# Hybrid block: windowed attention with sinks, gated linear recurrence, squared-ReLU feed-forward

A Trainium2 kernel in Tile, and a series of changes to it. Each change is traced through the code, then its result is given.

The kernel normalises and transposes the input in four column blocks into `u`, and projects keys, values, queries and recurrence inputs, with both operands split into a high and a low F32R part so that each of these products is a sum of three matmuls. Attention runs over `NPAIR` head pairs and two halves, while `next_fill` projects most of the remaining chunks at deferred priority beside it. The recurrence, the output projection and the feed-forward follow, using TensorE for products, ScalarE for table functions and copies, and VectorE and GpSimd for the rest. Large tiles share slots by tag (`a`, `b`, `c`, `d`, `e`, `raw`, `ws`) and matmul results share two PSUM banks per tag. Data dependencies between tiles are tracked and given semaphores automatically; `behind` and `chained` add ordering edges on top of them.

## The inputs

The reference program's inputs, by name, type and shape:

~~~text
x: float32 [1, 1024, 1024]
meta_tokens: float32 [16, 1024]
g_pre_mix: float32 [1, 1024]
w_in: float32 [1, 1024, 1792]
conv_w: float32 [1, 4, 512]
conv_b: float32 [1, 512]
w_a: float32 [1, 8, 64, 64]
b_a: float32 [1, 512]
w_x: float32 [1, 8, 64, 64]
b_x: float32 [1, 512]
lru_lambda: float32 [1, 512]
attn_sinks: float32 [1, 8]
w_out: float32 [1, 1024, 1024]
g_post_mix: float32 [1, 1024]
g_pre_ffn: float32 [1, 1024]
w_ff1: float32 [1, 1024, 4096]
w_ff2: float32 [1, 4096, 1024]
g_post_ffn: float32 [1, 1024]
~~~

## The kernel

This version passes the check below. Parts that the changes do not touch are left out, as marked.

~~~python
import math
from contextlib import ExitStack, contextmanager
import concourse.bass as bass
import concourse.tile as tile
from concourse import mybir
from concourse.masks import make_identity
from concourse._compat import with_exitstack
F32 = mybir.dt.float32
F32R = mybir.dt.float32r
AF = mybir.ActivationFunctionType
ALU = mybir.AluOpType
PSUM = bass.MemoryType.PSUM
DRAM = bass.MemoryType.DRAM
P = 128
D = 1024
KC = D // P
T = 1024
NMETA = 16
TT = T + NMETA
HD = 64
NPAIR = 4
NLRU = 4
DFF = 4096
NFF = DFF // P
EPS = 1e-6
NEG = -1e30
FILL_LAG = 1000
Q_COL, K_COL, V_COL, X_COL, Y_COL = 0, 512, 640, 768, 1280
# ... lines 29 to 35 left out
):
# ... lines 37 to 39 left out
    const = ctx.enter_context(tc.tile_pool(name="const", bufs=1))
    small = ctx.enter_context(tc.tile_pool(name="small", bufs=4))
    slab = ctx.enter_context(tc.tile_pool(name="slab", bufs=1))
    ps = ctx.enter_context(tc.tile_pool(name="ps", bufs=2, space=PSUM))
    dpool = ctx.enter_context(tc.tile_pool(name="dpool", bufs=1, space=DRAM))
    bufs = {"raw": 2, "ws": 4, "a": 16, "b": 17, "c": 8, "d": 4, "e": 2}
    uid = [0]
    def slot(tag, shape, dt=F32):
        uid[0] += 1
        return slab.tile(shape, dt, tag=tag, name=f"{tag}{uid[0]}", bufs=bufs[tag])
    def pair(tag, shape):
        return slot(tag, shape, F32R), slot(tag, shape, F32R)
    def bank(tag, shape=(P, 512)):
        uid[0] += 1
        return ps.tile(list(shape), F32, tag=tag, name=f"ps_{tag}{uid[0]}")
    def f32(ap):
        return ap.bitcast(F32)
    @contextmanager
    def deferred(n):
        tc.cur_priority += n
        yield
        tc.cur_priority -= n
    last_lut = [None]
    def lut(*args, **kwargs):
        ins = nc.scalar.activation(*args, **kwargs).ins
        if last_lut[0] is not None:
            tc.add_manual_dep(
                ins, last_lut[0],
                mybir.DependencyInfo(
                    mybir.DependencyClass.NoSync, mybir.DependencyReason.DATA
                ),
                reason="lut",
            )
        last_lut[0] = ins.name
        return ins
    def split(hi, lo, src, eng=None):
        if eng is None:
            nc.scalar.copy(hi, src)
        else:
            eng.tensor_copy(hi, src)
        low = nc.vector.tensor_tensor(lo, src, f32(hi), op=ALU.subtract).ins
        mark[0] = low.name
        return low
    mark = [None]
    def behind(name, *inss):
        for ins in inss:
            tc.add_manual_dep(
                ins, name,
                mybir.DependencyInfo(
                    mybir.DependencyClass.NoSync, mybir.DependencyReason.DATA
                ),
                reason="order",
            )
    def split_scaled(hi, lo, src, scale):
        high = nc.scalar.activation(hi, src, AF.Copy, scale=scale).ins
        low = nc.vector.scalar_tensor_tensor(
            lo, src, scale, f32(hi), op0=ALU.mult, op1=ALU.subtract
        ).ins
        return high, low
    def mm3(dst, lhs, rhs, start, stop):
        (lh, ll), (rh, rl) = lhs, rhs
        nc.tensor.matmul(dst, lh, rh, start=start, stop=False, skip_group_check=True)
        nc.tensor.matmul(dst, lh, rl, start=False, stop=False, skip_group_check=True)
        last_mm[0] = nc.tensor.matmul(
            dst, ll, rh, start=False, stop=stop, skip_group_check=True
        ).ins.name
    last_mm = [None]
    ident = const.tile([P, P], F32, name="ident")
    make_identity(nc, ident)
    meta_t = slot("d", [NMETA, D])
    nc.sync.dma_start(meta_t, meta_tokens)
    xt = []
    def load_x(i):
        t_ = slot("c", [P, D])
        nc.sync.dma_start(t_, x[i * P : (i + 1) * P, :])
        xt.append(t_)
    load_x(0)
    load_x(1)
    g_r = slot("e", [16, P])
    nc.sync.dma_start(g_r[0:8, :], g_pre_mix.rearrange("o (k p) -> (o k) p", p=P))
    nc.sync.dma_start(g_r[8:16, :], g_pre_ffn.rearrange("o (k p) -> (o k) p", p=P))
    gcol = const.tile([P, 16], F32, name="gcol")
    pg = bank("o")
    nc.tensor.transpose(pg[:, :16], g_r, ident[:16, :16])
    nc.vector.tensor_copy(gcol, pg[:, :16])
    g_mix_col, g_ffn_col = gcol[:, 0:8], gcol[:, 8:16]
    half_pow = const.tile([P, 1], F32, name="half_pow")
    nc.gpsimd.memset(half_pow, -0.5)
    def rstd_of(ssq_parts, n=P):
        ms = small.tile([P, 1], F32, name="ms", tag="ms")
        if len(ssq_parts) == 1:
            nc.gpsimd.tensor_scalar(ms[:n], ssq_parts[0], EPS, None, op0=ALU.add)
        else:
            nc.vector.scalar_tensor_tensor(
                ms[:n], ssq_parts[0], EPS, ssq_parts[1], op0=ALU.add, op1=ALU.add
            )
        rs = small.tile([P, 1], F32, name="rs", tag="rs")
        last_pow[0] = nc.gpsimd.tensor_tensor(
            rs[:n], ms[:n], half_pow[:n], op=ALU.pow
        ).ins.name
        return rs[:n]
    last_pow = [None]
    eps_col = const.tile([P, 1], F32, name="eps_col")
    def load_root(ins):
        nc.gpsimd.memset(eps_col, EPS)
        root = small.tile([P, 1], F32, name="root", tag="root")
        behind(ins.name, lut(root, eps_col, AF.Sqrt))
    def root_rstd(ssq, bias, n=P):
        sd = small.tile([P, 1], F32, name="sd", tag="sd")
        lut(sd[:n], ssq, AF.Sqrt, bias=bias)
        rs = small.tile([P, 1], F32, name="rs", tag="rs")
        nc.vector.reciprocal(rs[:n], sd[:n])
        return rs[:n]
    def load_cols(cols, tag="ws"):
        raw = slot("raw", [P, KC, P])
        o = 0
        for c0, n in cols:
            w, lo = c0
            nc.sync.dma_start(
                raw[:, :, o : o + n],
                w[:, lo : lo + n].rearrange("(k p) c -> p k c", p=P),
            )
            o += n
        hi, lo_ = pair(tag, [P, KC, P])
        split(hi, lo_, raw)
        return hi, lo_
    def w_q(j):
        return load_cols(
            [((w_in, Q_COL + HD * j), HD), ((w_in, Q_COL + HD * (j + 4)), HD)]
        )
    def w_x_chunk(c):
        return load_cols([((w_in, X_COL + P * c), P)])
    def w_y_chunk(c):
        return load_cols([((w_in, Y_COL + P * c), P)])
    u = [pair("a", [P, TT]) for _ in range(KC)]
    RMS_SC = 1.0 / math.sqrt(D)
    def norm_rows(src, n, link=False):
        xn = slot("d", [P, D])
        ssq = small.tile([P, 1], F32, name="ssq", tag="ssq")
        ins = nc.scalar.activation(
            xn[:n], src, AF.Square, scale=RMS_SC, accum_out=ssq[:n]
        ).ins
        if link:
            chained(0, ins)
        rs = rstd_of([ssq[:n]], n)
        ins = nc.vector.tensor_scalar(xn[:n], src, rs, None, op0=ALU.mult).ins
        if link:
            chained(1, ins)
        return xn
    def project(w, pieces, sink):
        wh, wl = w
        for t0, n in pieces:
            acc = bank("acc")
            for kc in range(KC):
                uh, ul = u[kc]
                mm3(
                    acc[:, :n], (wh[:, kc, :], wl[:, kc, :]),
                    (uh[:, t0 : t0 + n], ul[:, t0 : t0 + n]),
                    kc == 0, kc == KC - 1,
                )
            sink(acc[:, :n], t0, n)
    def part(acc, w, piece, k, last=2):
        t0, n = piece
        for kc in range(KC):
            last_mm[0] = nc.tensor.matmul(
                acc[:, :n], w[k // 2][:, kc, :], u[kc][k % 2][:, t0 : t0 + n],
                start=k == 0 and kc == 0, stop=k == last and kc == KC - 1,
                skip_group_check=True,
            ).ins.name
    ALL = [(0, 272), (272, 256), (528, 256), (784, 256)]
    REAL2 = [(16, 512), (528, 512)]
    khh = [slot("b", [P, T], F32R) for _ in range(2)]
    kl = [slot("b", [P, T], F32R) for _ in range(2)]
    HALF = (slice(0, HD), slice(HD, P))
    for h in range(2):
        nc.gpsimd.memset(f32(kl[h][HALF[1 - h]]), 0.0)
    zero = slot("ws", [P, 512])
    nc.vector.memset(zero, 0.0)
    km = const.tile([P, 4, P], F32R, name="km")
    vm = const.tile([P, 2, P], F32R, name="vm")
    nc.vector.tensor_copy(km.rearrange("p a b -> p (a b)"), zero)
    flip = [0]
    def normed(b):
        rows = [(meta_t, NMETA)] if b == 0 else []
        rows += [(xt[2 * b], P), (xt[2 * b + 1], P)]
        return [(norm_rows(s[:m], m), m) for s, m in rows]
    last = [None, None]
    def chained(e, ins):
        if last[e] is not None:
            behind(last[e], ins)
        last[e] = ins.name
    def high_w(raw, tag="ws"):
        hi, lo = pair(tag, [P, KC, P])
        chained(0, nc.scalar.copy(hi, raw).ins)
        return hi, lo
    def low_w(w, raw):
        chained(1, nc.vector.tensor_tensor(w[1], raw, f32(w[0]), op=ALU.subtract).ins)
    def transposed(b, xn, after=None):
        t0, n = ALL[b]
        for kc in range(KC):
            flip[0] += 1
            pt = bank(("pt", "o", "s")[flip[0] % 3])
            o = 0
            for s, m in xn:
                ins = nc.tensor.transpose(
                    pt[:, o : o + m], s[:m, kc * P : (kc + 1) * P], ident[:m, :m]
                )
                if after:
                    behind(after, ins.ins)
                o += m
            uh, ul = u[kc]
            high = split_scaled(
                uh[:, t0 : t0 + n], ul[:, t0 : t0 + n], pt[:, :n],
                g_mix_col[:, kc : kc + 1],
            )
            if b == 0:
                chained(0, high[0])
                chained(1, high[1])
    def fetch(cols, tag="raw"):
        raw = slot(tag, [P, KC, P])
        o = 0
        for lo, n in cols:
            nc.sync.dma_start(
                raw[:, :, o : o + n],
                w_in[:, lo : lo + n].rearrange("(k p) c -> p k c", p=P),
            )
            o += n
        return raw
    def split_w(raw, tag="ws"):
        hi, lo_ = pair(tag, [P, KC, P])
        split(hi, lo_, raw)
        return hi, lo_
    xn = normed(0)
    rk = fetch([(K_COL, P)])
    rv = fetch([(V_COL, P)])
    rq = fetch([(Q_COL, HD), (Q_COL + 4 * HD, HD)], "e")
    load_x(2)
    load_x(3)
    rx = fetch([(X_COL, P)], "e")
    for i in range(4, 8):
        load_x(i)
    wk = high_w(rk, "b")
    transposed(0, xn)
    low_w(wk, rk)
    wv = high_w(rv, "b")
    low_w(wv, rv)
    wq = high_w(rq)
    low_w(wq, rq)
    nsink = const.tile([P, 8], F32, name="nsink")
    nc.sync.dma_start(nsink, attn_sinks[0].partition_broadcast(P))
    prm_r = slot("d", [8, 512])
    nc.sync.dma_start(prm_r[0:4, :], conv_w[0])
    for i, src in ((4, conv_b), (7, lru_lambda)):
        nc.sync.dma_start(prm_r[i : i + 1, :], src)
    for i, src in enumerate((b_a, b_x)):
        for s in range(2):
            nc.sync.dma_start(
                prm_r[5 + s : 6 + s, :].rearrange("o (c t k) -> t o c k", t=2, k=HD)[i],
                src.rearrange("o (c t k) -> t o c k", t=2, k=HD)[s],
            )
    vk = [slot("b", [P, 8, P], F32R) for _ in range(2)]
    vt = slot("c", [P, TT])
    def high_k(hh, src):
        return [nc.scalar.copy(hh[h][HALF[h]], src[HALF[h]]).ins for h in range(2)]
    def low_k(hh, lo, src):
        return [
            nc.vector.tensor_tensor(
                lo[h][HALF[h]], src[HALF[h]], f32(hh[h][HALF[h]]), op=ALU.subtract
            ).ins
            for h in range(2)
        ]
    def sink_k(acc, t0, n):
        o = NMETA if t0 == 0 else 0
        c = slice(t0 + o - NMETA, t0 - NMETA + n)
        parts = [([khh[0][:, c], khh[1][:, c]], [kl[0][:, c], kl[1][:, c]], acc[:, o:])]
        if o:
            m, mk = slice(0, NMETA), slice(P - NMETA, P)
            parts.append(
                ([km[:, 0, mk], km[:, 1, mk]], [km[:, 2, mk], km[:, 3, mk]], acc[:, m])
            )
        ops = [[], []]
        for hh, lo, src in parts:
            ops[0] += high_k(hh, src)
        for hh, lo, src in parts:
            ops[1] += low_k(hh, lo, src)
        if o:
            for e in range(2):
                for ins in ops[e]:
                    chained(e, ins)
    def sink_v(acc, t0, n):
        ins = nc.scalar.copy(vt[:, t0 : t0 + n], acc).ins
        if t0 == 0:
            chained(0, ins)
    def new_q():
        q = pair("b", [P, T])
        def sink_q(acc, t0, n):
            c = slice(t0 - NMETA, t0 - NMETA + n)
            for h in range(2):
                r = HALF[h]
                nc.scalar.activation(q[h][r, c], acc[r], AF.Copy, scale=-(HD ** -0.5))
            for h in range(2):
                r, o = HALF[h], HALF[1 - h]
                nc.vector.scalar_tensor_tensor(
                    q[h][o, c], acc[r], -(HD ** -0.5), f32(q[h][r, c]),
                    op0=ALU.mult, op1=ALU.subtract,
                )
        return q, sink_q
    def new_x(tag="d"):
        xr = slot(tag, [P, TT])
        def sink_x(acc, t0, n):
            nc.scalar.copy(xr[:, t0 : t0 + n], acc)
        return xr, sink_x
    done = [None, None]
    q0, sink_q0 = new_q()
    xr0, sink_x0 = new_x("c")
    for b in range(4):
        if b:
            transposed(b, xn if b == 1 else normed(b), done[b])
        piece = ALL[b]
        if b == 0:
            acc = [bank("acc"), bank("acc")]
            for a, w in zip(acc, (wk, wv)):
                part(a, w, piece, 0)
                part(a, w, piece, 1)
            xn = [(norm_rows(xt[2], P, True), P)]
            part(acc[0], wk, piece, 2)
            sink_k(acc[0][:, : piece[1]], *piece)
            xn.append((norm_rows(xt[3], P, True), P))
            part(acc[1], wv, piece, 2)
            sink_v(acc[1][:, : piece[1]], *piece)
            wx = high_w(rx)
            low_w(wx, rx)
            for w, (t0, n), sink in ((wq, (16, 256), sink_q0), (wx, piece, sink_x0)):
                acc = bank("acc")
                for k in range(3):
                    part(acc, w, (t0, n), k)
                sink(acc[:, :n], t0, n)
            done.append(last_mm[0])
            continue
        project(wk, [piece], sink_k)
        project(wv, [piece], sink_v)
        project(wq, [piece], sink_q0)
        project(wx, [piece], sink_x0)
        done.append(last_mm[0])
    for h in range(2):
        r, o, m = HALF[h], HALF[1 - h], slice(P - NMETA, P)
        nc.gpsimd.dma_start(f32(khh[h][o]), f32(khh[h][r]))
        nc.gpsimd.dma_start(f32(km[o, h, m]), f32(km[r, h, m]))
    prm = const.tile([P, NLRU, 8], F32, name="prm")
    pp = bank("o")
    for c in range(NLRU):
        nc.tensor.transpose(
            pp[:, c * 8 : (c + 1) * 8], prm_r[:, c * P : (c + 1) * P], ident[:8, :8]
        )
    nc.vector.tensor_copy(prm.rearrange("p a b -> p (a b)"), pp[:, :32])
    nc.vector.tensor_scalar(nsink, nsink, -1.0, None, op0=ALU.mult)
    above = const.tile([P, P], F32, name="above")
    nc.gpsimd.memset(above, 1.0)
    nc.gpsimd.affine_select(
        out=above, in_=above, pattern=[[1, P]], compare_op=ALU.is_gt, fill=0.0, base=0,
        channel_multiplier=-1,
    )
    above_i = above.bitcast(mybir.dt.int32)
    far = const.tile([P, P - NMETA], F32, name="far")
    nc.gpsimd.memset(far, -NEG)
    lam = prm[:, :, 7]
    sm = [const.tile([P, NLRU], F32, name=f"sm{i}") for i in range(5)]
    base_e = const.tile([P, NLRU], F32, name="base_e")
# ... lines 408 to 422 left out
    m8sp = const.tile([P, NLRU], F32, name="m8sp")
    m4sp = const.tile([P, NLRU], F32, name="m4sp")
    nc.vector.tensor_scalar(m8sp, sv, -8.0, None, op0=ALU.mult)
    nc.vector.tensor_scalar(m4sp, sv, -4.0, None, op0=ALU.mult)
    def put_v(dst, src):
        for h in range(2):
            hi, lo = dst[h][..., HALF[h]], dst[h][..., HALF[1 - h]]
            split(hi, lo, src[..., HALF[h]])
    vmt = const.tile([P, P], F32, name="vmt")
# ... lines 432 to 443 left out
    def at_pair(cp):
        for half in range(2):
            at[half][cp] = pair("b", [P, 2, 512])
    def scores(j, half, q):
        sn = slot("c", [P, 2, 4, P + 1])
        negm = small.tile([P, 2, 4], F32, name="negm", tag="negm")
        den = small.tile([P, 2, 4], F32, name="den", tag="den")
        rden = small.tile([P, 2, 4], F32, name="rden", tag="rden")
        for h in range(2):
            nc.gpsimd.tensor_copy(
                sn[:, h, :, P], nsink[:, j + 4 * h : j + 4 * h + 1].to_broadcast([P, 4])
            )
        for h in range(2):
            for bp in range(2):
                sp_ = bank("s", (P, 2, 256))
                def qk(dst, b, hi, lo):
                    c = slice(b * P, (b + 1) * P)
                    nc.tensor.matmul(
                        dst, q[h][:, c], hi, start=True, stop=False,
                        skip_group_check=True,
                    )
                    nc.tensor.matmul(
                        dst, q[h][:, c], lo, start=False, stop=True,
                        skip_group_check=True,
                    )
                for i in range(2):
                    b = 4 * half + 2 * bp + i
                    if b == 0:
                        qk(sp_[:, i, 0:P], b, km[:, h, :], km[:, 2 + h, :])
                        qk(sp_[:, i, P:256], b, khh[h][:, 0:P], kl[h][:, 0:P])
                    else:
                        c = slice((b - 1) * P, (b + 1) * P)
                        qk(sp_[:, i, :], b, khh[h][:, c], kl[h][:, c])
                s_ = sn[:, h, 2 * bp : 2 * bp + 2, 0:P]
                nc.scalar.copy(s_, sp_[:, :, P:256])
                nc.vector.copy_predicated(
                    s_, above_i.rearrange("p (a b) -> p a b", a=1).to_broadcast([P, 2, P]),
                    sp_[:, :, 0:P],
                )
                if half == 0 and bp == 0:
                    w = slice(0, P - NMETA)
                    nc.vector.copy_predicated(sn[:, h, 0, w], above_i[:, w], far)
            nc.vector.tensor_reduce(
                negm[:, h, :], sn[:, h], axis=mybir.AxisListType.X, op=ALU.min
            )
            for k in range(4):
                lut(
                    sn[:, h, k, :], sn[:, h, k, :], AF.Exp, scale=-1.0,
                    bias=negm[:, h, k : k + 1], accum_out=den[:, h, k : k + 1],
                )
            nc.vector.reciprocal(rden[:, h, :], den[:, h, :])
# ... lines 495 to 499 left out
    def attend(j, half, sn):
# ... lines 501 to 516 left out
        for h in range(2):
            po = bank("o")
            def av(kb, oc, n, pc, first, last):
                v = vm[:, h, :] if kb == 0 else vk[h][:, kb - 1, :]
                for k, p_ in enumerate(pp[h]):
                    nc.tensor.matmul(
                        po[:, oc : oc + n], v, p_[:, pc : pc + n],
                        start=first and k == 0, stop=last and k == 1,
                        skip_group_check=True,
                    )
            kb0 = 4 * half
            av(kb0, 0, P, 0, True, False)
            for i in range(3):
                av(kb0 + 1 + i, i * P, 256, P + 256 * i, False, False)
            av(kb0 + 4, 3 * P, P, 7 * P, False, True)
            r, o = HALF[h], HALF[1 - h]
            whole = flat[r, 0:512]
            nc.scalar.copy(whole, po[o, :])
            nc.vector.tensor_tensor(whole, po[r, :], whole, op=ALU.add)
        ah, al = at[half][j // 2]
        split(ah[:, j % 2, :], al[:, j % 2, :], flat[:, 0:512])
    xc = [None] * NLRU
    def conv(c, xr, tag="d"):
        y = slot(tag, [P, TT])
        nc.vector.tensor_scalar(
            y, xr, prm[:, c, 3:4], prm[:, c, 4:5], op0=ALU.mult, op1=ALU.add
        )
        for k in (2, 1, 0):
            s = 3 - k
            nc.vector.scalar_tensor_tensor(
                y[:, s:], xr[:, : TT - s], prm[:, c, k : k + 1], y[:, s:],
                op0=ALU.mult, op1=ALU.add,
            )
        xc[c] = y
    ys, y_copies = [None] * NLRU, {}
    def fill_q(j):
        def run(w):
            q, sink = new_q()
            project(w, REAL2, sink)
            qs[j] = q
        return run
    def fill_x(c):
        def run(w):
            xr, sink = new_x()
            project(w, ALL, sink)
            conv(c, xr, "b" if c == 3 else "d")
        return run
    def fill_y(c):
        def run(w):
            y = slot("b" if c in (1, 2) else "d", [P, T])
            def sink(acc, t0, n):
                ins = nc.vector.tensor_copy(y[:, t0 - NMETA : t0 - NMETA + n], acc).ins
                y_copies.setdefault(c, ins.name)
            project(w, REAL2, sink)
            ys[c] = y
        return run
    qs = [q0] + [None] * 3
    conv(0, xr0)
    fills = []
    for kind, j in (("q", 1), ("x", 1), ("q", 2), ("x", 2), ("q", 3), ("x", 3)):
        if kind == "q":
            fills.append((lambda j=j: w_q(j), fill_q(j)))
        else:
            fills.append((lambda j=j: w_x_chunk(j), fill_x(j)))
    for c in range(NLRU):
        fills.append((lambda c=c: w_y_chunk(c), fill_y(c)))
    loaded = [fills[0][0]()]
    def next_fill():
        i = len(loaded) - 1
        if i + 1 < len(fills):
            loaded.append(fills[i + 1][0]())
        else:
            loaded.append(None)
        fills[i][1](loaded[i])
    prev = None
    for j in range(NPAIR):
        for half in range(2):
            if j % 2 == 0 and half == 0:
                at_pair(j // 2)
            gate_after = last_lut[0]
            sn = scores(j, half, qs[j])
            if True:
                with deferred(FILL_LAG):
                    next_fill()
            if prev is not None:
                attend(*prev)
            prev = (j, half, sn)
    attend(*prev)
    graw = slot("e", [P, NLRU, P])
    for i, w in enumerate((w_a, w_x)):
        for s in range(2):
            nc.sync.dma_start(
                graw[HALF[s], :, HD * i : HD * i + HD],
                w[0, s::2].rearrange("n c d -> c n d"),
            )
    gw = slot("e", [P, 2, NLRU, P], F32R)
    behind(gate_after, nc.scalar.copy(gw[:, 0], graw).ins)
    nc.vector.tensor_tensor(gw[:, 1], graw, f32(gw[:, 0]), op=ALU.subtract)
    rg = [None] * NLRU
    def gates(c):
        ch, cl = pair("b", [P, TT])
        split(ch, cl, xc[c])
        z = [slot("c", [P, TT]) for _ in range(2)]
        for t0, n in ((0, 348), (348, 348), (696, 344)):
            acc = []
            for s in range(2):
                flip[0] += 1
                acc.append(bank(("s", "pt", "o")[flip[0] % 3]))
            for k, (a, b) in enumerate(((0, ch), (0, cl), (1, ch))):
                for s in range(2):
                    nc.tensor.matmul(
                        acc[s][:, :n], gw[HALF[s], a, c, :], b[HALF[s], t0 : t0 + n],
                        start=k == 0, stop=k == 2, skip_group_check=True,
                    )
            for s in range(2):
                lut(
                    z[s][:, t0 : t0 + n], acc[s][:, :n], AF.Sigmoid,
                    bias=prm[:, c, 5 + s : 6 + s],
                )
        gi = f32(ch)
        for s in range(2):
            nc.gpsimd.dma_start(gi[HALF[s]], z[s][HALF[1]])
        nc.gpsimd.dma_start(z[0][HALF[1]], z[1][HALF[0]])
        rg[c] = *z, gi
    def scaled_x(c):
        return nc.vector.tensor_tensor(rg[c][1], rg[c][2], xc[c], op=ALU.mult).ins
    av = [None] * NLRU
    def decay(c):
        r = rg[c][0]
        av[c] = slot("b", [P, TT])
        lut(av[c], r, AF.Exp, scale=m8sp[:, c : c + 1])
        lut(r, r, AF.Tanh, scale=m4sp[:, c : c + 1])
    def recur(c):
        r, gi, _ = rg[c]
        lut(r, r, AF.Sqrt, scale=-1.0)
        nc.vector.scalar_tensor_tensor(r, av[c], 1.0, r, op0=ALU.add, op1=ALU.mult)
        nc.vector.tensor_tensor(gi, gi, r, op=ALU.mult)
        nc.vector.tensor_tensor_scan(r, av[c], gi, 0.0, op0=ALU.mult, op1=ALU.add)
    def rec_out(c, half, eng=None):
        o = 512 * half
        y, h = ys[c][:, o : o + 512], rg[c][0]
        nc.vector.tensor_tensor(y, y, h[:, NMETA + o : NMETA + o + 512], op=ALU.mult)
        ah, al = at[half][2 + c // 2]
        split(ah[:, c % 2, :], al[:, c % 2, :], y, eng)
    wo_raw = [None] * KC
    def load_wo(kc, tag):
        raw = slot(tag, [P, D])
        if kc < 4:
            nc.sync.dma_start(raw[0:HD, :], w_out[HD * kc : HD * kc + HD, :])
            o = HD * (kc + 4)
            nc.sync.dma_start(raw[HD:P, :], w_out[o : o + HD, :])
        else:
            nc.sync.dma_start(raw, w_out[P * kc : P * kc + P, :])
        wo_raw[kc] = raw
    wo = [None] * KC
    def split_wo(kc, tag, eng=None):
        wo[kc] = pair(tag, [P, D])
        split(wo[kc][0], wo[kc][1], wo_raw[kc], eng)
    for c in range(NLRU):
        gates(c)
    for c in range(2, NLRU):
        next_fill()
        for k in (0, 1) if c == 2 else (2, 3):
            behind(y_copies[2], scaled_x(k))
    for cs in ((0, 1), (2, 3)):
        for c in cs:
            decay(c)
        for c in cs:
            recur(c)
        if cs[0] == 0:
            load_wo(0, "raw")
            load_wo(1, "raw")
            load_wo(2, "d")
            load_wo(3, "raw")
            split_wo(0, "ws", nc.vector)
            for kc in range(1, 4):
                split_wo(kc, "a")
        at[0][2 + cs[0] // 2] = pair("b", [P, 2, 512])
        for c in cs:
            for half in range(2):
                y = ys[c][:, 512 * half : 512 * half + 512]
                lut(y, y, AF.Gelu_apprx_tanh)
        for c in cs:
            rec_out(c, 0, nc.vector if c == 1 else None)
        for kc in range(4 + cs[0], 6 + cs[0]):
            load_wo(kc, ("d", "raw")[kc % 2])
# ... lines 703 to 709 left out
    t4_dram = dpool.tile([P, 2, 4, 512], F32, name="t4_dram")
    u2f = [[None] * 4 for _ in range(2)]
    def out_mm(t, po, kcs):
        half, o = t // 4, (t % 4) * P
        s = slice(o, o + P)
        for n in range(2):
            c = slice(512 * n, 512 * n + 512)
            for kc in kcs:
                ah, al = at[half][kc // 2]
                mm3(
                    po[n], (ah[:, kc % 2, s], al[:, kc % 2, s]),
                    (wo[kc][0][:, c], wo[kc][1][:, c]), kc == 0, kc == KC - 1,
                )
    def out_banks(t):
        tag = ("pt", "o", "acc", "s", "pt", "acc", "s", "pt")[t]
        return [bank(tag), bank(tag)]
    def out_norm(t, po):
# ... lines 727 to 729 left out
        ssq = [small.tile([P, 1], F32, name=f"sq{n}", tag=f"sq{n}") for n in range(2)]
# ... lines 731 to 743 left out
        ssq2 = small.tile([P, 1], F32, name="ssq", tag="ssq")
# ... lines 745 to 747 left out
        return xr
    def u2_tiles(t, xn):
        half = t // 4
        if u2f[half][0] is None:
# ... lines 752 to 773 left out
    def w1_load(dst, b, p, a0, a1):
        c0 = 256 * p
        nc.sync.dma_start(dst, w1v[b][:, :, c0 + P * a0 : c0 + P * a1])
    def combine(dst, x0, x1, op):
        return nc.vector.tensor_tensor(dst, x0, x1, op=op).ins
    def operand(tiles):
        pairs = []
        for t_ in tiles:
            hi, lo = pair("b", [P, 2, 512])
            split(hi, lo, t_)
            pairs.append((hi, lo))
        return pairs
    def product(acc, w, op, first):
        wh, wl = w
        for kc in range(4):
            hh, ll = op[kc // 2]
            mm3(
                acc, (wh[:, kc, :], wl[:, kc, :]), (hh[:, kc % 2, :], ll[:, kc % 2, :]),
                first and kc == 0, kc == 3,
            )
    LO, HI = slice(0, P), slice(P, 2 * P)
    s_dram = dpool.tile([16, P, 4, 256], F32, name="s_dram")
# ... lines 796 to 819 left out
    def early(b, p0, hl):
        raw = slot("raw", [P, 2, 4, P])
        for k in range(2):
            w1_load(raw[:, k], b, p0 + k, 0, 1)
        split(*hl, raw)
        return {p0 + k: (hl[0][:, k], hl[1][:, k]) for k in range(2)}
    a11_early, a12_early = {}, {}
    def fetch_b(p):
        r1 = slot(("e", "raw")[p % 2], [P, 4, 256])
        nc.sync.dma_start(r1, s_dram[p])
        return r1
    def prep_b(p):
        hi, lo = pair("ws", [P, 4, 256])
        split(hi, lo, raw_b.pop(p))
        return (hi[:, :, HI], lo[:, :, HI]), (hi[:, :, LO], lo[:, :, LO])
    def fetch_c(p):
        r1 = slot(("e", "raw")[third.index(p) % 2], [P, 4, 256])
        w1_load(r1, 1, p, 0, 2)
        return r1
    def prep_c(p):
        r1 = raw_c.pop(p)
        hi, lo = pair("ws", [P, 4, 256])
        split(hi, lo, r1)
        return (hi[:, :, LO], lo[:, :, LO]), (hi[:, :, HI], lo[:, :, HI])
    fb = {k: [None] * 8 for k in ("11", "12", "21", "22")}
    FTAG = {
# ... lines 846 to 848 left out
    def block(k, p):
        q = p // 2
        if fb[k][q] is None:
            fb[k][q] = slot(FTAG[k][q], [P, 2, 512])
        return fb[k][q][:, p % 2, :]
    def activate(k, q):
        t_ = fb[k][q]
        nc.scalar.activation(t_, t_, AF.Relu)
        return nc.scalar.activation(t_, t_, AF.Square).ins
# ... lines 858 to 864 left out
    ESH = [P, 2, 4, P]
    def p1(p, w):
        ya[p] = bank(("acc", "s")[p // 2 % 2])
        product(ya[p], w, b11, True)
        nc.scalar.copy(block("11", p), ya[p])
    def p2(p, w):
        y2 = bank("pt")
        product(y2, w, b21, True)
        nc.vector.tensor_tensor(block("11", p), y2, block("11", p), op=ALU.add)
# ... lines 874 to 897 left out
    def t_sums(c):
        for i in range(2):
            combine(t3[i][:, :, c], u2f[1][2 + i][:, :, c], u2f[1][i][:, :, c], ALU.subtract)
            combine(t2[i][:, :, c], t3[i][:, :, c], u2f[0][i][:, :, c], ALU.add)
            hi, lo = ot2[i]
            split(hi[:, :, c], lo[:, :, c], t2[i][:, :, c])
# ... lines 904 to 917 left out
    def t_rest(k):
        i = k % 2
        if k < 2:
            behind(mark[0], combine(u2f[1][i], u2f[1][i], u2f[0][i], ALU.subtract))
        elif k < 4:
            behind(mark[0], combine(t2[i], u2f[0][2 + i], t2[i], ALU.subtract))
        else:
            hl = pair("a", [P, 2, 512])
            late = mark[0]
            behind(late, split(*hl, t2[i]))
            for n in range(2):
                nc.sync.dma_start(t4_dram[:, n, 2 * i : 2 * i + 2, :], f32(hl[n]))
# ... lines 930 to 949 left out
    def p5(p):
        yb[p] = bank(("pt", "o")[p % 2])
        product(yb[p], wb[p][0], ot1, True)
        nc.vector.tensor_tensor(block("22", p), yb[p], block("21", p), op=ALU.add)
# ... lines 954 to 975 left out
    def product_by_parts(acc, w, op):
        for k, (a, b) in enumerate(((0, 0), (1, 0), (0, 1))):
            for kc in range(4):
                nc.tensor.matmul(
                    acc, w[a][:, kc, :], op[kc // 2][b][:, kc % 2, :],
                    start=k == 0 and kc == 0, stop=k == 2 and kc == 3,
                    skip_group_check=True,
                )
    w2v = w_ff2.rearrange("(q s a p) (b c) -> q a b p s c", s=2, a=2, p=P, b=2)
    ADD, SUB = ALU.add, ALU.subtract
    PLAN = [
# ... lines 987 to 994 left out
    LASTW = [
# ... lines 996 to 998 left out
    def fetch_2(n):
# ... lines 1000 to 1012 left out
        return raws
    def prep_2(n, tag="ws"):
        i, q = steps[n]
        fx, wx, _ = PLAN[i]
# ... lines 1017 to 1060 left out
    COLS = (slice(0, 512), slice(512, 1024))
    def squares(sq, src, n):
        p_ = small.tile([P, 1], F32, name=f"sq{n}", tag=f"sq{n}")
        nc.scalar.activation(sq, src, AF.Square, scale=RMS_SC, accum_out=p_)
        return p_
    def finish_early(j):
        acc = facc["1", j]
        o = slot("a", [P, D])
        ssq = [squares(o[:, c], acc[:, c], n) for n, c in enumerate(COLS)]
        nc.scalar.activation(ssq[0], ssq[0], AF.Identity, bias=eps_col)
        rs = root_rstd(ssq[1], ssq[0])
        nc.vector.scalar_tensor_tensor(
            o, acc, rs, gffn_b, op0=ALU.mult, op1=ALU.mult
        )
        t = 4 + j
        nc.gpsimd.dma_start(out[t * P : (t + 1) * P, :], o, accum_op=ALU.add)
    halves = {}
    def finish_half(j):
        o = slot("a", [P, D])
        acc, c = facc["0", j], COLS[1]
        ssq = small.tile([P, 1], F32, name=f"late{j}", tag=f"late{j}", bufs=1)
        nc.scalar.activation(
            o[:, c], acc[:, c], AF.Square, scale=RMS_SC, accum_out=ssq
        )
        nc.scalar.activation(ssq, ssq, AF.Identity, bias=eps_col)
        h = None
        if j > 2:
            h = slot("d", [P, D])
            nc.sync.dma_start(h, out[j * P : (j + 1) * P, :])
            behind(w_low[0], combine(o[:, c], acc[:, c], gffn_b[:, c], ALU.mult))
        halves[j] = h, o, ssq
    def finish_late(j, y, parts):
        h, o, ssq = halves[j]
        acc = facc["0", j]
        for k, c in enumerate(parts):
            yield k
            ins = combine(acc[:, c], y[k], acc[:, c], ALU.add)
            if k == 1:
                behind(w_low[0], ins)
            if j < 3:
                w_low[0] = nc.vector.scalar_tensor_tensor(
                    o, acc, root_rstd(squares(o[:, c], acc[:, c], 0), ssq), gffn_b,
                    op0=ALU.mult, op1=ALU.mult,
                ).ins.name
                nc.gpsimd.dma_start(out[j * P : (j + 1) * P, :], o, accum_op=ALU.add)
                continue
            part = small.tile([P, 1], F32, name=f"part{k}", tag=f"part{k}")
            nc.vector.tensor_tensor_reduce(
                out=o[:, c], in0=acc[:, c], in1=acc[:, c], scale=RMS_SC * RMS_SC,
                scalar=ssq, op0=ALU.mult, op1=ALU.add, accum_out=part,
            )
            ssq = part
            if k == 1:
                rs = root_rstd(ssq, 0.0)
            w_low[0] = combine(o[:, c], acc[:, c], gffn_b[:, c], ALU.mult).name
        if j < 3:
            return
        for c, eng in zip(COLS[::-1], (nc.sync, nc.scalar)):
            w_low[0] = nc.vector.scalar_tensor_tensor(
                o[:, c], o[:, c], rs, h[:, c], op0=ALU.mult, op1=ALU.add
            ).ins.name
            eng.dma_start(out[j * P : (j + 1) * P, c], o[:, c])
    written = set()
    def evict(i, j, y, late):
        for half, b, sign in PLAN[i][2]:
            if (half, j) not in facc:
                facc[half, j] = slot("b" if half == "1" else "a", [P, D])
            dst = facc[half, j][:, COLS[b]]
            if (half, j, b) not in written:
                written.add((half, j, b))
                nc.scalar.activation(dst, y, AF.Copy, scale=sign)
            elif sign > 0:
                behind(late, combine(dst, y, dst, ALU.add))
            else:
                behind(late, combine(dst, dst, y, ALU.subtract))
    def step_mm(acc, j, q, ops, cols):
        fh, fl, wh, wl = ops
        c = slice(j * P, (j + 1) * P)
        for s_ in range(2):
            mm3(
                acc, (fh[:, s_, c], fl[:, s_, c]),
                (wh[:, s_, cols], wl[:, s_, cols]),
                q == 0 and s_ == 0, q == 7 and s_ == 1,
            )
    HALVES = (slice(0, 256), slice(256, 512))
    def col_parts(i, j):
        return HALVES if i == 6 and j == 3 else COLS[:1]
    LAST = 3
    EARLY = [(5, 3), (5, 5), (5, 7), (6, 1)]
# ... lines 1150 to 1183 left out
_INS = ['x', 'meta_tokens', 'g_pre_mix', 'w_in', 'conv_w', 'conv_b', 'w_a', 'b_a', 'w_x',
        'b_x', 'lru_lambda', 'attn_sinks', 'w_out', 'g_post_mix', 'g_pre_ffn', 'w_ff1',
        'w_ff2', 'g_post_ffn']
_OUTS = [((1, 1024, 1024), 'float32')]
def kernel(**inputs):
# ... lines 1189 to 1197 left out
    for name in _INS:
        a = _np.ascontiguousarray(inputs[name])
        arrays[f"in_{name}_dram"] = a
        args.append(nc.dram_tensor(f"in_{name}_dram", a.shape, _mybir.dt.from_np(a.dtype), kind="ExternalInput").ap())
    for i, (shape, dtype) in enumerate(_OUTS):
        dt = _mybir.dt.from_np(_np.dtype(dtype))
        args.append(nc.dram_tensor(f"out_{i}_dram", shape, dt, kind="ExternalOutput").ap())
# ... lines 1205 to 1210 left out
~~~

## The check

Each version is built for the chip and then run in the instruction-level simulator with its race detector on. The run must end, and the outputs must be finite and agree with the reference within bounds. A version can fail by a data race (a PSUM bank conflict among them), a semaphore race, a deadlock, NaN or inf, wrong values, a read of memory that it has not written, or a refusal by the build. The simulator fills memory that was never written with NaN and refuses most reads of bytes that still belong to an earlier tile. Tile gives a tile its slot at its first write; tiles of one tag take their slots in the order in which the code first writes them, while other ready work may be reordered; a deadlock over slots is found when the kernel is built.

## Change 1, to the kernel above

~~~diff
--- before.py
+++ after.py
@@ -548,7 +548,7 @@
                 op0=ALU.mult, op1=ALU.add,
             )
         xc[c] = y
-    ys, y_copies = [None] * NLRU, {}
+    ys = [None] * NLRU
     def fill_q(j):
         def run(w):
             q, sink = new_q()
@@ -563,10 +563,9 @@
         return run
     def fill_y(c):
         def run(w):
-            y = slot("b" if c in (1, 2) else "d", [P, T])
+            y = slot("b" if c == 1 else "d", [P, T])
             def sink(acc, t0, n):
-                ins = nc.vector.tensor_copy(y[:, t0 - NMETA : t0 - NMETA + n], acc).ins
-                y_copies.setdefault(c, ins.name)
+                nc.vector.tensor_copy(y[:, t0 - NMETA : t0 - NMETA + n], acc)
             project(w, REAL2, sink)
             ys[c] = y
         return run
@@ -639,7 +638,7 @@
         nc.gpsimd.dma_start(z[0][HALF[1]], z[1][HALF[0]])
         rg[c] = *z, gi
     def scaled_x(c):
-        return nc.vector.tensor_tensor(rg[c][1], rg[c][2], xc[c], op=ALU.mult).ins
+        nc.vector.tensor_tensor(rg[c][1], rg[c][2], xc[c], op=ALU.mult)
     av = [None] * NLRU
     def decay(c):
         r = rg[c][0]
@@ -674,10 +673,11 @@
         split(wo[kc][0], wo[kc][1], wo_raw[kc], eng)
     for c in range(NLRU):
         gates(c)
-    for c in range(2, NLRU):
+    with deferred(2 * FILL_LAG):
+        for c in range(NLRU):
+            scaled_x(c)
+    for _ in range(2):
         next_fill()
-        for k in (0, 1) if c == 2 else (2, 3):
-            behind(y_copies[2], scaled_x(k))
     for cs in ((0, 1), (2, 3)):
         for c in cs:
             decay(c)
~~~

The change places the `y` tile for `c == 2` under tag `d`, drops `y_copies`, and issues all four `scaled_x` calls at deferred priority before the last two `next_fill` calls. Two things are to be checked: whether the `d` slots for the last two `y` tiles can be freed without waiting on those fills, and whether each `scaled_x(c)` completes before `recur(c)` reads `rg[c][1]`.

Tag `d` has 4 slots. Before the last two fills they hold `xc[0]`, `xc[1]` and `xc[2]`, written by `conv`, and `ys[0]`; `xc[3]` and `ys[1]` are `b` tiles. Each `xc[c]` is read by `split(ch, cl, xc[c])` in `gates(c)` and by `scaled_x(c)`. `scaled_x(c)` writes over the existing tile `z[1]`, so it needs no slot, and its inputs come from `gates(c)` and `conv`. It carries no `behind` edge any more, and `deferred(2 * FILL_LAG)` changes only its rank among ready work. Three `d` slots therefore come free without either fill; the two `y` tiles take two and `load_wo(2, "d")` can take the third.

`recur(c)` unpacks `r, gi, _ = rg[c]`, so its `gi` is the tile that `scaled_x(c)` rewrites. All four `scaled_x` calls precede every `recur` in the code, so `nc.vector.tensor_tensor(gi, gi, r, op=ALU.mult)` is a tracked read after that write, whatever the priorities. The rewrite itself is ordered after the two DMAs that read `z[1]`, so no gate half is lost and each chunk is multiplied once.

Verdict: it passes the check.

Result: the version passed the check.

## Change 2, to the kernel above

~~~diff
--- before.py
+++ after.py
@@ -563,7 +563,7 @@
         return run
     def fill_y(c):
         def run(w):
-            y = slot("b" if c in (1, 2) else "d", [P, T])
+            y = slot("b" if c == 1 else "d", [P, T])
             def sink(acc, t0, n):
                 ins = nc.vector.tensor_copy(y[:, t0 - NMETA : t0 - NMETA + n], acc).ins
                 y_copies.setdefault(c, ins.name)
~~~

The change places the `y` tile that `fill_y` makes for `c == 2` under tag `d` instead of tag `b`. Two things are to be checked: whether that tile's `d` slot is released by readers that do not themselves wait on `y_copies[2]`, and whether the `b` and `d` tiles first written afterwards, such as those of `decay` and `load_wo`, still find slots in code order.

Tag `d` has 4 slots. `conv` puts `xc[0]`, `xc[1]` and `xc[2]` there, and `fill_y(0)` puts `ys[0]` there, so all four are taken when the fill for `c == 2` begins. Its `y` gets a slot at its first write, the `tensor_copy` recorded as `y_copies[2]`. `scaled_x(k)` must still read `xc[k]`, and `behind(y_copies[2], scaled_x(k))` puts all four calls after that copy. `ys[0]` is read by `rec_out(0, ...)`, which multiplies it by the scan of `recur(0)`; that scan needs the `gi` that `scaled_x(0)` writes. So every one of the 4 holders waits for the copy, and the copy waits for one of the 4 slots.

Tag `b` has one tile fewer to hold, so the `av` tiles of `decay` are not what blocks. In `d`, the last `y` and `load_wo(2, "d")` come after the blocked tile in code order and cannot pass it. The two `REAL2` pieces of the blocked `y` keep both `acc` banks, because only its copies read them, so the last fill cannot start either. No `d` slot is ever released, and the build finds a deadlock.

Verdict: it deadlocks.

Result: the version deadlocked.

~~~text
DeadlockException: Deadlock detected!
Tile d334_2627 (needed by I-2653, InstTensorCopy from kernel.py::568) is waiting for a slot of tag 'd' of pool 'slab' (bufs=4); all of that tag's slots are held by d113_931, d146_1227, d188_1620, d251_2135.
Tile ps_acc338_2683 (needed by I-2684, InstMatmult from kernel.py::101) is waiting for a slot of tag 'acc' of pool 'ps' (bufs=2); all of that tag's slots are held by ps_acc335_2628, ps_acc336_2654.
Tile a348_2767 (needed by I-2769, InstTensorCopy from kernel.py::77) is waiting for a slot of tag 'a' of pool 'slab' (bufs=16); all of that tag's slots are held by a10_94, a11_95, a12_96, a13_97, a14_98, a15_99, a16_100, a17_101, a18_102, a19_103, a20_104, a21_105, a6_90, a7_91, a8_92, a9_93.
[cut]
~~~

## Change 3, to the kernel above

~~~diff
--- before.py
+++ after.py
@@ -115,7 +115,7 @@
         xt.append(t_)
     load_x(0)
     load_x(1)
-    g_r = slot("e", [16, P])
+    g_r = const.tile([16, P], F32, name="g_r")
     nc.sync.dma_start(g_r[0:8, :], g_pre_mix.rearrange("o (k p) -> (o k) p", p=P))
     nc.sync.dma_start(g_r[8:16, :], g_pre_ffn.rearrange("o (k p) -> (o k) p", p=P))
     gcol = const.tile([P, 16], F32, name="gcol")
@@ -213,12 +213,22 @@
     HALF = (slice(0, HD), slice(HD, P))
     for h in range(2):
         nc.gpsimd.memset(f32(kl[h][HALF[1 - h]]), 0.0)
-    zero = slot("ws", [P, 512])
-    nc.vector.memset(zero, 0.0)
-    km = const.tile([P, 4, P], F32R, name="km")
+    zeros = slot("ws", [P, 512], F32R)
+    nc.vector.memset(f32(zeros), 0.0)
     vm = const.tile([P, 2, P], F32R, name="vm")
-    nc.vector.tensor_copy(km.rearrange("p a b -> p (a b)"), zero)
     flip = [0]
+    idle = bank("acc")
+    def load(n, cols, after=None):
+        for _ in range(n):
+            ins = nc.tensor.matmul(
+                idle[:, :cols], zeros[:, :P], zeros[:, :cols], start=True, stop=True,
+                skip_group_check=True,
+            ).ins
+            if after:
+                behind(after, ins)
+        return ins.name
+    load(7, 512)
+    load(6, 256)
     def normed(b):
         rows = [(meta_t, NMETA)] if b == 0 else []
         rows += [(xt[2 * b], P), (xt[2 * b + 1], P)]
@@ -285,6 +295,9 @@
     low_w(wv, rv)
     wq = high_w(rq)
     low_w(wq, rq)
+    km = slot("e", [P, 4, 2 * P], F32R)
+    nc.gpsimd.memset(f32(km[:, 0:2, 0 : P - NMETA]), 0.0)
+    nc.gpsimd.memset(f32(km[:, 2:4, :]), 0.0)
     nsink = const.tile([P, 8], F32, name="nsink")
     nc.sync.dma_start(nsink, attn_sinks[0].partition_broadcast(P))
     prm_r = slot("d", [8, 512])
@@ -294,7 +307,7 @@
     for i, src in enumerate((b_a, b_x)):
         for s in range(2):
             nc.sync.dma_start(
-                prm_r[5 + s : 6 + s, :].rearrange("o (c t k) -> t o c k", t=2, k=HD)[i],
+                prm_r[5 + s : 6 + s, :].rearrange("o (c t k) -> t o c k", t=2, k=HD)[i ^ s],
                 src.rearrange("o (c t k) -> t o c k", t=2, k=HD)[s],
             )
     vk = [slot("b", [P, 8, P], F32R) for _ in range(2)]
@@ -313,7 +326,7 @@
         c = slice(t0 + o - NMETA, t0 - NMETA + n)
         parts = [([khh[0][:, c], khh[1][:, c]], [kl[0][:, c], kl[1][:, c]], acc[:, o:])]
         if o:
-            m, mk = slice(0, NMETA), slice(P - NMETA, P)
+            m, mk = slice(0, NMETA + P), slice(P - NMETA, 2 * P)
             parts.append(
                 ([km[:, 0, mk], km[:, 1, mk]], [km[:, 2, mk], km[:, 3, mk]], acc[:, m])
             )
@@ -362,15 +375,17 @@
                 part(a, w, piece, 0)
                 part(a, w, piece, 1)
             xn = [(norm_rows(xt[2], P, True), P)]
+            xn.append((norm_rows(xt[3], P, True), P))
             part(acc[0], wk, piece, 2)
             sink_k(acc[0][:, : piece[1]], *piece)
-            xn.append((norm_rows(xt[3], P, True), P))
             part(acc[1], wv, piece, 2)
             sink_v(acc[1][:, : piece[1]], *piece)
             wx = high_w(rx)
             low_w(wx, rx)
-            for w, (t0, n), sink in ((wq, (16, 256), sink_q0), (wx, piece, sink_x0)):
-                acc = bank("acc")
+            for w, (t0, n), sink, tag in (
+                (wq, (16, 256), sink_q0, "o"), (wx, piece, sink_x0, "acc"),
+            ):
+                acc = bank(tag)
                 for k in range(3):
                     part(acc, w, (t0, n), k)
                 sink(acc[:, :n], t0, n)
@@ -382,7 +397,7 @@
         project(wx, [piece], sink_x0)
         done.append(last_mm[0])
     for h in range(2):
-        r, o, m = HALF[h], HALF[1 - h], slice(P - NMETA, P)
+        r, o, m = HALF[h], HALF[1 - h], slice(P - NMETA, 2 * P)
         nc.gpsimd.dma_start(f32(khh[h][o]), f32(khh[h][r]))
         nc.gpsimd.dma_start(f32(km[o, h, m]), f32(km[r, h, m]))
     prm = const.tile([P, NLRU, 8], F32, name="prm")
@@ -469,8 +484,7 @@
                 for i in range(2):
                     b = 4 * half + 2 * bp + i
                     if b == 0:
-                        qk(sp_[:, i, 0:P], b, km[:, h, :], km[:, 2 + h, :])
-                        qk(sp_[:, i, P:256], b, khh[h][:, 0:P], kl[h][:, 0:P])
+                        qk(sp_[:, i, :], b, km[:, h, :], km[:, 2 + h, :])
                     else:
                         c = slice((b - 1) * P, (b + 1) * P)
                         qk(sp_[:, i, :], b, khh[h][:, c], kl[h][:, c])
@@ -606,7 +620,7 @@
     for i, w in enumerate((w_a, w_x)):
         for s in range(2):
             nc.sync.dma_start(
-                graw[HALF[s], :, HD * i : HD * i + HD],
+                graw[HALF[s], :, HALF[i ^ s]],
                 w[0, s::2].rearrange("n c d -> c n d"),
             )
     gw = slot("e", [P, 2, NLRU, P], F32R)
@@ -633,13 +647,15 @@
                     z[s][:, t0 : t0 + n], acc[s][:, :n], AF.Sigmoid,
                     bias=prm[:, c, 5 + s : 6 + s],
                 )
-        gi = f32(ch)
-        for s in range(2):
-            nc.gpsimd.dma_start(gi[HALF[s]], z[s][HALF[1]])
-        nc.gpsimd.dma_start(z[0][HALF[1]], z[1][HALF[0]])
-        rg[c] = *z, gi
-    def scaled_x(c):
-        return nc.vector.tensor_tensor(rg[c][1], rg[c][2], xc[c], op=ALU.mult).ins
+        rg[c] = z
+    def gather(c):
+        z, gi = rg[c], slot("b" if c > 1 else "c", [P, TT])
+        first = nc.vector.tensor_copy(gi[HALF[0]], z[0][HALF[1]]).ins
+        nc.gpsimd.tensor_copy(z[0][HALF[1]], z[1][HALF[1]])
+        nc.vector.tensor_copy(gi[HALF[1]], z[1][HALF[0]])
+        nc.vector.tensor_tensor(gi, gi, xc[c], op=ALU.mult)
+        rg[c] = z[0], gi
+        return first
     av = [None] * NLRU
     def decay(c):
         r = rg[c][0]
@@ -647,7 +663,7 @@
         lut(av[c], r, AF.Exp, scale=m8sp[:, c : c + 1])
         lut(r, r, AF.Tanh, scale=m4sp[:, c : c + 1])
     def recur(c):
-        r, gi, _ = rg[c]
+        r, gi = rg[c]
         lut(r, r, AF.Sqrt, scale=-1.0)
         nc.vector.scalar_tensor_tensor(r, av[c], 1.0, r, op0=ALU.add, op1=ALU.mult)
         nc.vector.tensor_tensor(gi, gi, r, op=ALU.mult)
@@ -674,10 +690,12 @@
         split(wo[kc][0], wo[kc][1], wo_raw[kc], eng)
     for c in range(NLRU):
         gates(c)
-    for c in range(2, NLRU):
-        next_fill()
-        for k in (0, 1) if c == 2 else (2, 3):
-            behind(y_copies[2], scaled_x(k))
+        if c < 2:
+            gather(c)
+    next_fill()
+    for c in (2, 3):
+        behind(y_copies[2], gather(c))
+    next_fill()
     for cs in ((0, 1), (2, 3)):
         for c in cs:
             decay(c)
~~~

The change moves `km` to tag `e` and widens it, adds idle matmuls, swaps gate halves by `i ^ s`, and replaces the gate DMAs with `gather`. Two things are to be checked: whether every `km` element that `scores` reads at `b == 0` is written, and whether `gather` puts matching gate halves in `z[0]` and `gi` with slots free under tags `b` and `c`.

The memsets zero columns 0 to 111 of `km` planes 0 and 1 and all 256 columns of planes 2 and 3. At `t0 == 0`, `mk` is 112:256: `high_k` fills `HALF[h]` of plane `h`, and `low_k` fills `HALF[h]` of plane `2 + h`. The DMA into `km[o, h, m]`, also 112:256, fills the other half of plane `h`. `qk` reads planes `h` and `2 + h` whole, and every element has a writer. The `e` slot is free once `low_w(wq, rq)` has read `rq`.

With `HALF[i ^ s]`, `z[0]` holds the `w_a` gate then the `w_x` gate, and `z[1]` the reverse; `prm_r` places the biases by the same index. `gather` collects both `w_x` halves in `gi`, and moves `z[1][HALF[1]]` into `z[0][HALF[1]]` after that half was read. In `c`, chunks 0 and 1 keep 2 tiles each once `z[1]` is released, plus 4 for chunks 2 and 3: 8 of 8. In `b`, 8 attention operands, `xc[3]`, `ys[1]`, `ys[2]` and two `gi` make 13 of 17. `gather(0)` and `gather(1)` have no `y_copies[2]` edge, so they free `d` slots for the last `y`.

Verdict: it passes the check.

Result: the version passed the check.

## Change 4, on top of change 3

~~~diff
--- before.py
+++ after.py
@@ -213,22 +213,12 @@
     HALF = (slice(0, HD), slice(HD, P))
     for h in range(2):
         nc.gpsimd.memset(f32(kl[h][HALF[1 - h]]), 0.0)
-    zeros = slot("ws", [P, 512], F32R)
-    nc.vector.memset(f32(zeros), 0.0)
+    zero = slot("ws", [P, 512])
+    nc.vector.memset(zero, 0.0)
+    km = const.tile([P, 4, P], F32R, name="km")
     vm = const.tile([P, 2, P], F32R, name="vm")
+    nc.vector.tensor_copy(km.rearrange("p a b -> p (a b)"), zero)
     flip = [0]
-    idle = bank("acc")
-    def load(n, cols, after=None):
-        for _ in range(n):
-            ins = nc.tensor.matmul(
-                idle[:, :cols], zeros[:, :P], zeros[:, :cols], start=True, stop=True,
-                skip_group_check=True,
-            ).ins
-            if after:
-                behind(after, ins)
-        return ins.name
-    load(7, 512)
-    load(6, 256)
     def normed(b):
         rows = [(meta_t, NMETA)] if b == 0 else []
         rows += [(xt[2 * b], P), (xt[2 * b + 1], P)]
@@ -391,11 +381,14 @@
                 sink(acc[:, :n], t0, n)
             done.append(last_mm[0])
             continue
-        project(wk, [piece], sink_k)
-        project(wv, [piece], sink_v)
-        project(wq, [piece], sink_q0)
-        project(wx, [piece], sink_x0)
-        done.append(last_mm[0])
+        if b == 2:
+            continue
+        if b == 3:
+            piece = REAL2[1]
+        for w, sink in ((wk, sink_k), (wv, sink_v), (wq, sink_q0), (wx, sink_x0)):
+            project(w, [piece], sink)
+            if w is wv:
+                done.append(last_mm[0])
     for h in range(2):
         r, o, m = HALF[h], HALF[1 - h], slice(P - NMETA, 2 * P)
         nc.gpsimd.dma_start(f32(khh[h][o]), f32(khh[h][r]))
~~~

The change removes the idle matmuls, restores the early `const` allocation of `km`, and projects the last two blocks together as `REAL2[1]`. Two things are to be checked: whether the later `e`-slot `km` is the one every reader uses and is fully written, and whether `u` columns 528 to 1039 and the `done` entries exist when the joined projection and `transposed` use them.

The name `km` is bound twice: to the `const` tile, whose one access is the copy from `zero`, and later to `slot("e", [P, 4, 2 * P], F32R)`. `sink_k`, the copy loop and `scores` all execute after the second binding and look the name up when they run, so every reader gets the `e` tile. Its memsets fill columns 0:112 of planes 0 and 1 and all of planes 2 and 3, `sink_k` fills `HALF[h]` of columns 112:256, and the DMA with `m` = 112:256 fills the other half of planes 0 and 1. Nothing read is unwritten.

The `continue` at `b == 2` stands after `transposed`, which has written `u` columns 528:784; `b == 3` writes 784:1040 before `piece` becomes (528, 512). Those 512 fp32 outputs fill one `acc` bank exactly. The sinks then cover key and query columns 512:1024, and 528:1040 of `vt` and `xr0`. `done` starts with two `None` entries; `b == 0` appends `done[2]` and the `wv` pass of `b == 1` appends `done[3]`. Both name matmuls earlier than the transposes placed behind them, so no circle arises.

Verdict: it passes the check.

Result: the version passed the check.

## Change 5, on top of change 3

~~~diff
--- before.py
+++ after.py
@@ -397,7 +397,7 @@
         project(wx, [piece], sink_x0)
         done.append(last_mm[0])
     for h in range(2):
-        r, o, m = HALF[h], HALF[1 - h], slice(P - NMETA, 2 * P)
+        r, o, m = HALF[h], HALF[1 - h], slice(P - NMETA, P)
         nc.gpsimd.dma_start(f32(khh[h][o]), f32(khh[h][r]))
         nc.gpsimd.dma_start(f32(km[o, h, m]), f32(km[r, h, m]))
     prm = const.tile([P, NLRU, 8], F32, name="prm")
~~~

The change narrows the slice `m` of the `km` copy between partition halves from `P - NMETA : 2 * P` to `P - NMETA : P`. Two things are to be checked: whether columns `P : 2 * P` of `km[HALF[1 - h], h]` are written before they are read, and whether the matmuls of `scores` at `b == 0` read only `km` columns that `sink_k`, the memsets or the copy fill.

For plane `h` of `km`, columns 0:112 are zeroed on all partitions by the first memset. `sink_k` at `t0 == 0` writes `mk` = 112:256, but `high_k` writes only partitions `HALF[h]`. The other half, `HALF[1 - h]`, has one writer for its later columns, the DMA into `km[o, h, m]`, and `m` is now 112:128. Columns 128:256 of `km[HALF[1 - h], h]`, 64 partitions by 128 columns for each `h`, are written by no line.

In `scores` at `b == 0` the call is `qk(sp_[:, i, :], b, km[:, h, :], km[:, 2 + h, :])`. Planes 2 and 3 are zeroed in full and are safe. Plane `h` is the moving operand on all 128 partitions and all 256 columns, so the first such matmul, with `h` = 0, reads partitions 64:128 of columns 128:256. `km` sits in an `e` slot that the weight tile `rq` had before, so those bytes still belong to `rq` and the read is refused. A chip would be harmed too: the low part of the query, held on those partitions, would multiply leftover weights instead of the high part of the keys.

Verdict: it reads memory that it has not written, or goes out of bounds.

Result: the version read memory that it had not written, or went out of bounds.

~~~text
RuntimeError: Attempt to read data for sbuf tensor e54_234 (id: 64) accessed memory that's potentially conflicting with
  - e32_157 (line 49, id: 50)
~~~

## Change 6, on top of change 3

~~~diff
--- before.py
+++ after.py
@@ -231,7 +231,7 @@
     load(6, 256)
     def normed(b):
         rows = [(meta_t, NMETA)] if b == 0 else []
-        rows += [(xt[2 * b], P), (xt[2 * b + 1], P)]
+        rows += [(t_, P) for t_ in xt[2 * b : 2 * b + (4 if b == 2 else 2)]]
         return [(norm_rows(s[:m], m), m) for s, m in rows]
     last = [None, None]
     def chained(e, ins):
@@ -391,11 +391,14 @@
                 sink(acc[:, :n], t0, n)
             done.append(last_mm[0])
             continue
-        project(wk, [piece], sink_k)
-        project(wv, [piece], sink_v)
-        project(wq, [piece], sink_q0)
-        project(wx, [piece], sink_x0)
-        done.append(last_mm[0])
+        if b == 2:
+            continue
+        if b == 3:
+            piece = REAL2[1]
+        for w, sink in ((wk, sink_k), (wv, sink_v), (wq, sink_q0), (wx, sink_x0)):
+            project(w, [piece], sink)
+            if w is wv:
+                done.append(last_mm[0])
     for h in range(2):
         r, o, m = HALF[h], HALF[1 - h], slice(P - NMETA, 2 * P)
         nc.gpsimd.dma_start(f32(khh[h][o]), f32(khh[h][r]))
~~~

The change makes `normed(2)` return four row tiles, skips projection at `b == 2`, and projects `REAL2[1]` at `b == 3`. Two things are to be checked: whether four live `xn` tiles fit the four `d` slots while `prm_r` awaits its transposes, and whether `transposed` writes every `u` column of the joined piece when `xn` holds more rows than `ALL[b]` covers.

Tag `d` has 4 slots. `prm_r` holds one until its transposes into `pp`, an `o` bank first written after the block loop. `normed(2)` now makes four `xn` tiles before `transposed` runs; three take the remaining slots and the fourth waits. The first three are released only when all 8 `kc` passes have transposed them. Each pass takes a bank by `flip[0] % 3`, and `pt`, `o` and `s` have 2 banks each, 6 in all. `flip[0]` is 16 after two blocks, so `kc` 0 to 5 take all six, and `kc` 6 and 7 need an `s` and a `pt` bank.

A bank is freed only after its fourth transpose, which reads the fourth `xn`. So the fourth `xn` waits for a `d` slot, the three `xn` holders wait for banks for `kc` 6 and 7, and those banks wait for the fourth `xn`. `prm_r` cannot help, because `pp` waits for the same `o` banks.

The `u` columns are not at fault: `pt[:, :n]` keeps 256 columns for 528:784, and block 3 would write 784:1040. The build deadlocks before that matters.

Verdict: it deadlocks.

Result: the version deadlocked.

~~~text
DeadlockException: Deadlock detected!
Tile raw137_1048 (needed by I-1049, InstDMACopy from kernel.py::158) is waiting for a slot of tag 'raw' of pool 'slab' (bufs=2); all of that tag's slots are held by raw113_873, raw125_934.
Tile d85_561 (needed by I-563, InstActivation from kernel.py::179) is waiting for a slot of tag 'd' of pool 'slab' (bufs=4); all of that tag's slots are held by d55_239, d82_537, d83_545, d84_553.
Tile ws114_876 (needed by I-878, InstTensorCopy from kernel.py::77) is waiting for a slot of tag 'ws' of pool 'slab' (bufs=4); all of that tag's slots are held by ws52_230, ws53_231, ws66_328, ws67_329.
Tile ps_s92_611 (needed by I-612, InstMatmult from kernel.py::254) is waiting for a slot of tag 's' of pool 'ps' (bufs=2); all of that tag's slots are held by ps_s86_569, ps_s89_590.
[cut]
~~~

## Change 7, on top of change 3

~~~diff
--- before.py
+++ after.py
@@ -173,8 +173,24 @@
         return load_cols([((w_in, Y_COL + P * c), P)])
     u = [pair("a", [P, TT]) for _ in range(KC)]
     RMS_SC = 1.0 / math.sqrt(D)
-    def norm_rows(src, n, link=False):
+    def norm_rows(src, n, link=False, fast=False):
         xn = slot("d", [P, D])
+        if fast:
+            ss = [small.tile([P, 1], F32, name=f"hq{i}", tag=f"hq{i}") for i in range(2)]
+            nc.scalar.activation(
+                xn[:, :512], src[:, :512], AF.Square, scale=RMS_SC, accum_out=ss[0]
+            )
+            nc.vector.tensor_tensor_reduce(
+                out=xn[:, 512:], in0=src[:, 512:], in1=src[:, 512:], scale=RMS_SC * RMS_SC,
+                scalar=EPS, op0=ALU.mult, op1=ALU.add, accum_out=ss[1],
+            )
+            rs = small.tile([P, 1], F32, name="rs", tag="rs")
+            nc.gpsimd.tensor_tensor(ss[0], ss[0], ss[1], op=ALU.add)
+            nc.gpsimd.tensor_tensor(rs, ss[0], half_pow, op=ALU.pow)
+            for i in range(2):
+                c = slice(512 * i, 512 * i + 512)
+                nc.vector.tensor_scalar(xn[:, c], src[:, c], rs, None, op0=ALU.mult)
+            return xn
         ssq = small.tile([P, 1], F32, name="ssq", tag="ssq")
         ins = nc.scalar.activation(
             xn[:n], src, AF.Square, scale=RMS_SC, accum_out=ssq[:n]
@@ -232,7 +248,7 @@
     def normed(b):
         rows = [(meta_t, NMETA)] if b == 0 else []
         rows += [(xt[2 * b], P), (xt[2 * b + 1], P)]
-        return [(norm_rows(s[:m], m), m) for s, m in rows]
+        return [(norm_rows(s[:m], m, fast=b == 0 and m == P), m) for s, m in rows]
     last = [None, None]
     def chained(e, ins):
         if last[e] is not None:
@@ -257,6 +273,8 @@
                 if after:
                     behind(after, ins.ins)
                 o += m
+            if b == 0:
+                load(1, P, ins.ins.name)
             uh, ul = u[kc]
             high = split_scaled(
                 uh[:, t0 : t0 + n], ul[:, t0 : t0 + n], pt[:, :n],
@@ -307,7 +325,7 @@
     for i, src in enumerate((b_a, b_x)):
         for s in range(2):
             nc.sync.dma_start(
-                prm_r[5 + s : 6 + s, :].rearrange("o (c t k) -> t o c k", t=2, k=HD)[i ^ s],
+                prm_r[5 + s : 6 + s, :].rearrange("o (c t k) -> t o c k", t=2, k=HD)[i],
                 src.rearrange("o (c t k) -> t o c k", t=2, k=HD)[s],
             )
     vk = [slot("b", [P, 8, P], F32R) for _ in range(2)]
@@ -326,7 +344,7 @@
         c = slice(t0 + o - NMETA, t0 - NMETA + n)
         parts = [([khh[0][:, c], khh[1][:, c]], [kl[0][:, c], kl[1][:, c]], acc[:, o:])]
         if o:
-            m, mk = slice(0, NMETA + P), slice(P - NMETA, 2 * P)
+            m, mk = slice(0, NMETA), slice(P - NMETA, P)
             parts.append(
                 ([km[:, 0, mk], km[:, 1, mk]], [km[:, 2, mk], km[:, 3, mk]], acc[:, m])
             )
@@ -1105,6 +1123,7 @@
         if j > 2:
             h = slot("d", [P, D])
             nc.sync.dma_start(h, out[j * P : (j + 1) * P, :])
+        if j > 1:
             behind(w_low[0], combine(o[:, c], acc[:, c], gffn_b[:, c], ALU.mult))
         halves[j] = h, o, ssq
     def finish_late(j, y, parts):
@@ -1116,21 +1135,32 @@
             if k == 1:
                 behind(w_low[0], ins)
             if j < 3:
+                rs = root_rstd(squares(y[k], acc[:, c], 0), ssq)
+                done_ = COLS[0] if j == 2 else slice(0, D)
                 w_low[0] = nc.vector.scalar_tensor_tensor(
-                    o, acc, root_rstd(squares(o[:, c], acc[:, c], 0), ssq), gffn_b,
+                    o[:, done_], acc[:, done_], rs, gffn_b[:, done_],
                     op0=ALU.mult, op1=ALU.mult,
                 ).ins.name
+                if j == 2:
+                    nc.scalar.activation(o[:, COLS[1]], o[:, COLS[1]], AF.Copy, scale=rs)
                 nc.gpsimd.dma_start(out[j * P : (j + 1) * P, :], o, accum_op=ALU.add)
                 continue
-            part = small.tile([P, 1], F32, name=f"part{k}", tag=f"part{k}")
-            nc.vector.tensor_tensor_reduce(
-                out=o[:, c], in0=acc[:, c], in1=acc[:, c], scale=RMS_SC * RMS_SC,
-                scalar=ssq, op0=ALU.mult, op1=ALU.add, accum_out=part,
-            )
+            if k == 0:
+                part = squares(y[k], acc[:, c], 0)
+                nc.scalar.activation(part, part, AF.Identity, bias=ssq)
+            else:
+                part = small.tile([P, 1], F32, name="part", tag="part")
+                w_low[0] = nc.vector.tensor_tensor_reduce(
+                    out=o[:, c], in0=acc[:, c], in1=acc[:, c], scale=RMS_SC * RMS_SC,
+                    scalar=ssq, op0=ALU.mult, op1=ALU.add, accum_out=part,
+                ).ins.name
             ssq = part
             if k == 1:
                 rs = root_rstd(ssq, 0.0)
-            w_low[0] = combine(o[:, c], acc[:, c], gffn_b[:, c], ALU.mult).name
+            ins = combine(o[:, c], acc[:, c], gffn_b[:, c], ALU.mult)
+            if k == 1:
+                behind(w_low[0], ins)
+            w_low[0] = ins.name
         if j < 3:
             return
         for c, eng in zip(COLS[::-1], (nc.sync, nc.scalar)):
~~~

The change adds a split norm for the first full blocks and extra `load` matmuls, alters the `prm_r` index and the `km` slice in `sink_k`, and reworks the final norms. Two things are to be checked: whether the bias halves in `prm_r` match the `HALF[i ^ s]` layout of `graw`, and whether `km` columns `P : 2 * P` are written before the copy and `scores` read them.

`graw[HALF[s], :, HALF[i ^ s]]` puts gate `i` of block `s` in output half `i ^ s`. `prm_r` row `5 + s` now puts its bias in half `i`. For `s` = 0 the two agree; for `s` = 1 they are exchanged, so `z[1]` gets `b_a` on its `w_x` gate and `b_x` on its `w_a` gate. That is a fault of values, applied in the `Sigmoid` of `gates` and visible only when outputs are compared.

The `km` fault is met sooner. `mk` is now 112:128, so `high_k` fills only 16 columns of `km[HALF[h], h]`, and the memset of planes 0 and 1 covers only 0:112. Columns 128:256 of `km[HALF[h], h]` have no writer for either `h`. Right after the block loop, `nc.gpsimd.dma_start(f32(km[o, h, m]), f32(km[r, h, m]))` runs with `m` = 112:256, so its source includes those 128 columns. `scores` reads what this DMA writes and so comes after it. `km` took the `e` slot of `rq`, the unwritten bytes still belong to that tile, and the DMA's read is refused. On a chip leftover weights would stand in for keys 0 to 127.

Verdict: it reads memory that it has not written, or goes out of bounds.

Result: the version read memory that it had not written, or went out of bounds.

~~~text
RuntimeError: Attempt to read data for sbuf tensor e54_246 (id: 64) accessed memory that's potentially conflicting with
  - e32_161 (line 49, id: 50)
~~~
